# A change to a kernel

A Trainium2 kernel in raw Bass. Each change is traced through the code before it is run; then its result is given, and at the end why.

## The inputs

From the reference program:

~~~python
D_MODEL = 1024
BATCH = 1
SEQ = 256
DEPTH = 1
PLE_DIM = 256
MLA_HEADS = 8
QK_NOPE_DIM = 64
QK_ROPE_DIM = 32
V_HEAD_DIM = 64
Q_LORA_RANK = 384
KV_LORA_RANK = 256
ROPE_THETA = 10000.0
Q_BLOCK = 128
CONV_CHANNELS = 512
CONV_WIDTH = 31
MLA_WIDTH = MLA_HEADS * V_HEAD_DIM
D_MIX = MLA_WIDTH + CONV_CHANNELS
IN_PROJ_DIM = Q_LORA_RANK + KV_LORA_RANK + QK_ROPE_DIM + 2 * CONV_CHANNELS
D_FF = 2816
FFN_CONV_WIDTH = 3
NORM_EPS = 1e-6
DEPTH_2 = 2
CHUNK = 64
N_META = 16
DIFF_HEADS = 4
DIFF_HEAD_DIM = 64
DIFF_V_DIM = 2 * DIFF_HEAD_DIM
FOX_HEADS = 8
FOX_HEAD_DIM = 64
DIFF_QK_W = DIFF_HEADS * 2 * DIFF_HEAD_DIM
DIFF_V_W = DIFF_HEADS * DIFF_V_DIM
FOX_W = FOX_HEADS * FOX_HEAD_DIM
EVEN_IN_W = 2 * DIFF_QK_W + DIFF_V_W + 3 * FOX_W + FOX_HEADS
EVEN_MIX_W = DIFF_V_W + FOX_W
RET_HEADS = 4
RET_QK_DIM = D_MODEL // RET_HEADS
RET_V_DIM = 2 * RET_QK_DIM
RET_QK_W = RET_HEADS * RET_QK_DIM
RET_V_W = RET_HEADS * RET_V_DIM
RET_IN_W = 2 * RET_QK_W + 2 * RET_V_W
def setup_inputs(seed=0):
    out = dict(first_inputs(seed))
    for name, value in second_inputs(seed + 1).items():
        if name != "x":
            out[name + "_2"] = value
    return out
def setup_inputs(seed=0):
    import zlib
    import numpy as np
    out = dict(_drawn_inputs(seed))
    spreads = {}
    factors = {'g_q_a': 4.571,
     'g_kv_a': 3.035,
     'conv_b': 3.192,
     'conv_ln_b': 17.382,
     'ffn_dw_b': 8.0,
     'g_ple': 3.215,
     'diff_lambda_2': 5.55,
     'diff_subln_g_2': 35.53,
     'conv_ln_g': 2.726}
    for name, (base, spread) in spreads.items():
        noise = np.random.default_rng([zlib.crc32(name.encode()), seed]).standard_normal(out[name].shape)
        drawn = base * np.exp(spread * noise) if base else spread * noise
        out[name] = __import__('jax').numpy.asarray(drawn.astype(out[name].dtype))
    for name, factor in factors.items():
        out[name] = (out[name] * factor).astype(out[name].dtype)
    return out
~~~

## The kernel

This version passes the check below. Parts that the changes do not touch are left out, as marked.

~~~python
from contextlib import ExitStack
import numpy as np
import concourse.bass as bass
from concourse import mybir
F32 = mybir.dt.float32
F32R = mybir.dt.float32r
I32 = mybir.dt.int32
ALU = mybir.AluOpType
ACT = mybir.ActivationFunctionType
AX = mybir.AxisListType
P = 128
D = 1024
KD = D // P
N1 = 256
META = 16
N2 = N1 + META
HEADS, NOPE, ROPE, VDIM = 8, 64, 32, 64
QHEAD = NOPE + ROPE
QLORA, KVLORA = 384, 256
CONV_C, TAPS = 512, 31
# ... lines 21 to 25 left out
CHUNK = 64
# ... lines 27 to 32 left out
TOK = [(0, 80), (80, 128), (208, 64)]
SEEN = [80, 208, 272]
CH = 2048
# ... lines 36 to 40 left out
C0, P0, E0, PER = {}, {}, {}, {}
CHUNK_END = []
_p = _e = 0
for _name, _nc, _np in STAGES:
    C0[_name], P0[_name], E0[_name], PER[_name] = len(CHUNK_END), _p, _e, max(1, _nc // _np)
    _n = max(_nc, _np)
    CHUNK_END += [_e + (_n * (j + 1)) // _nc if _name != "kv" else _e + _n for j in range(_nc)]
    _p, _e = _p + _np, _e + _n
CHUNKS = len(CHUNK_END)
assert P0["even_dqk"] % 2 == P0["even_v0"] % 2 == P0["even_fqk"] % 2 == 0
# ... lines 51 to 53 left out
def starts(rows):
    at, out = 0, {}
    for name, n in rows:
        out[name] = at
        at += n
    return out, at
# ... lines 60 to 75 stand in the diff
    def up(self, by=1):
        self.n = self.n + by
        return self.n
def wait(eng, sem, value):
    if not isinstance(value, int) or value > 0:
        eng.wait_ge(sem, value)
# ... lines 82 to 89 left out
def build(nc, a, out):
    with ExitStack() as ctx:
        def sb(name, shape, dt=F32):
            return ctx.enter_context(nc.sbuf_tensor(name, shape, dt))
        def sem(name):
            return ctx.enter_context(nc.semaphore(name))
# ... lines 96 to 98 left out
        xh = sb("xh", [P, KD, N2], F32R)
        xl = sb("xl", [P, KD, N2], F32R)
# ... lines 101 to 110 left out
        lnv = sb("lnv", [P, N2])
# ... lines 112 to 118 left out
        fa = sb("fa", [P, 4, N2])
        ident = sb("ident", [P, P])
        ones = sb("ones", [P, P])
        rot = sb("rot", [QHEAD, QHEAD])
        ones_row = sb("ones_row", [8, N2])
        eps = sb("eps", [P, 3])
# ... lines 125 to 179 left out
        qs = e1("qs", [P, 16, N2], F32R)
        ks = e1("ks", [P, 16, N2], F32R)
        ql = nc.alloc_sbuf_tensor_at("ql", [P, KD, N2], F32R, offset=y_at)
        ve = e1("ve", [P, 3, 1024])
        fg = e1("fg", [8, 4, N2])
        fgs = e1("fgs", [104, N2], F32R)
        sel = e1("sel", [104, 8], F32R)
        alibi = e1("alibi", [P, 4, 3, N2])
        mask2 = e1("mask2", [P, 3, N2])
# ... lines 189 to 195 stand in the diff
        rv = r1("rv", [P, 3, RH * RV])
        rs = r1("rs", [P, 2, 3, N2])
        rsq = r1("rsq", [P, 2, N2])
        r_rstd = r1("r_rstd", [P, N2])
        decay = r1("decay", [P, 4, 3, N2])
        r2 = Arena()
# ... lines 202 to 209 left out
        ps = [ctx.enter_context(nc.psum_tensor(f"ps{b}", [P, 512], F32)) for b in range(8)]
        raw_landed = [sem("raw_landed0"), sem("raw_landed1")]
        w_hi_ready, w_lo_ready = sem("w_hi_ready"), sem("w_lo_ready")
        mm_done = sem("mm_done")
        ident_in, g_in, gates_in, rows1_in, x_in, small_in, const_in, table_in, decay_in, pos_in = sem("ident_in"), sem("g_in"), sem("gates_in"), sem("rows1_in"), sem("x_in"), sem("small_in"), sem("const_in"), sem("table_in"), sem("decay_in"), sem("pos_in")
        set_up, cols_t, cols_ready = sem("set_up"), sem("cols_t"), sem("cols_ready")
        xt_done, meta_done, meta_ready, pt_done, p_hi, p_ready = sem("xt_done"), sem("meta_done"), sem("meta_ready"), sem("pt_done"), sem("p_hi"), sem("p_ready")
        tile_ready, sq_ready, acc_ready, stat_ready, rstd_ready = sem("tile_ready"), sem("sq_ready"), sem("acc_ready"), sem("stat_ready"), sem("rstd_ready")
        mu_ready, var_ready, sub_ready, norm_ready, hn_ready, post_ready, h_ready = (sem(n) for n in ("mu_ready", "var_ready", "sub_ready", "norm_ready", "hn_ready", "post_ready", "h_ready"))
        gb_hi, raw_sub, raw_out, raw_ready = sem("gb_hi"), sem("raw_sub"), sem("raw_out"), sem("raw_ready")
        xh_ready, x_ready = sem("xh_ready"), sem("x_ready")
        dve_chain, act_chain, pool_chain = sem("dve_chain"), sem("act_chain"), sem("pool_chain")
        ang_ready, trig_ready = sem("ang_ready"), sem("trig_ready")
        g_scaled, g_sig, conv_in_ready = sem("g_scaled"), sem("g_sig"), sem("conv_in_ready")
        e_copied, e_ready, conv_step2, conv_mul = sem("e_copied"), sem("e_ready"), sem("conv_step2"), sem("conv_mul")
        conv_step, csq_ready, cstat_ready, cmu_ready, cvar_ready, crstd_ready = sem("conv_step"), sem("csq_ready"), sem("cstat_ready"), sem("cmu_ready"), sem("cvar_ready"), sem("crstd_ready")
        cn_ready, silu_ready, c_hi, c_ready = sem("cn_ready"), sem("silu_ready"), sem("c_hi"), sem("c_ready")
# ... lines 227 to 233 stand in the diff
        sel_ready, cum_ready, cum_hi, cum_lo = (sem(n) for n in ("sel_ready", "cum_ready", "cum_hi", "cum_lo"))
        lam_sum, lam_exp, lam_one, lam_done, lam_ready = (sem(n) for n in ("lam_sum", "lam_exp", "lam_one", "lam_done", "lam_ready"))
        oasq_ready, oastat, oarstd, oan, oa_hi, oa_lo, gain_ready, u_inv = (sem(n) for n in ("oasq_ready", "oastat", "oarstd", "oan", "oa_hi", "oa_lo", "gain_ready", "u_inv"))
        relu_ready = sem("relu_ready")
        rqk_ready, rv_ready, rs_done, rs_ready, ro_done, ro_ready, rsq_ready, rstat, r_rstd_ready, ron_ready = (sem(n) for n in ("rqk_ready", "rv_ready", "rs_done", "rs_ready", "ro_done", "ro_ready", "rsq_ready", "rstat", "r_rstd_ready", "ron_ready"))
        silu2_ready, y_mul, y_hi, y_ready = (sem(n) for n in ("silu2_ready", "y_mul", "y_hi", "y_ready"))
        ot_done, ot_ready, stored = sem("ot_done"), sem("ot_ready"), sem("stored")
# ... lines 241 to 244 left out
        def f32(ap):
            return ap.bitcast(F32)
# ... lines 247 to 250 left out
        ALL, LAST = slice(0, N2), slice(META, N2)
# ... lines 252 to 256 left out
        def _(sp):
# ... lines 258 to 261 left out
            def load(c, slot, first, second):
                wait(sp, w_lo_ready, 2 * (c - 1))
                for dst, src in (first, second):
                    sp.dma_start(dst, src).then_inc(raw_landed[slot], 16)
            def view(slot, kt, n):
                return raw[:, slot, 0:kt * n].rearrange("p (k n) -> p k n", k=kt)
            def rows(w, kt):
                return w.rearrange("(k p) n -> p k n", k=kt)
            def columns(c, slot, w, kt, col, n=256):
                half = (kt + 1) // 2
# ... lines 272 to 340 left out
            for n in range(4):
                half, t = n // 2, n % 2
# ... lines 343 to 347 left out
        def _(pool):
            chain = Count()
            def link(ins):
                ins.then_inc(pool_chain, 1)
                pool.wait_ge(pool_chain, chain.up())
# ... lines 353 to 417 left out
            def twice(i):
                for n in range(4):
# ... lines 420 to 429 left out
                    pool.wait_ge(q_twice, 8 * i + 2 * n + 1)
                    nc.gpsimd.tensor_copy(qs[0:64, at(s0 + 1), :], qs[64:P, at(s0 + 1), :]).then_inc(q_twice, 1)
            repeat(pool, 2, twice)
            def hidden(base, cols):
                def low(m, slot):
                    pool.wait_ge(f_hi, base + m + 1)
                    nc.gpsimd.tensor_tensor(fl[:, at(m), cols], fa[:, slot, cols], f32(fh[:, at(m), cols]), ALU.subtract).then_inc(f_ready, 1)
                def turn(i):
                    for u in range(4):
# ... lines 439 to 441 left out
                        nc.gpsimd.tensor_tensor(fa[:, u, cols], ra[:, u, cols], ra[:, u, cols], ALU.mult).then_inc(f_mul, 1)
# ... lines 443 to 450 left out
            sums(S_LN + 1, y, ALL)
            pool.wait_ge(stat_ready, S_LN + 2)
            pool.dma_start(decay[:], a["c_decay"]).then_inc(decay_in, 16)
            def y_low(i):
                for u in range(4):
                    m = 4 * i + u
                    pool.wait_ge(y_hi, m + 1)
                    nc.gpsimd.tensor_tensor(gl[:, at(m), LAST], fa[:, u, LAST], f32(gh[:, at(m), LAST]), ALU.subtract).then_inc(y_ready, 1)
            repeat(pool, 4, y_low)
            sums(S_LN + 2, y, LAST)
            hidden(FT + FT2, LAST)
            sums(S_LN + 3, y, LAST)
        @block.scalar
        def _(act):
            chain = Count()
            def link(ins):
# ... lines 467 to 480 stand in the diff
            def squares(n, k, src, cols=slice(0, N1)):
                act.wait_ge(*((e_copied, k // 2 + 1) if n == S_E else (tile_ready, TILES[n] + k + 1)))
                wait(act, acc_ready, KD * n + k - 1)
                A(sq[:, k % 2, cols], src, ACT.Square).then_inc(sq_ready, 1)
            def rms(n, width=N1):
                act.wait_ge(stat_ready, n + 1)
                nc.scalar.preload_act_table_set("natural_log_exp_and_others")
                link(A(lnv[:, 0:width], ps[4][:, 0:width], ACT.Ln, bias=eps[:, 0:1], scale=1.0 / D))
                A(rstd[:, n % 3, 0:width], lnv[:, 0:width], ACT.Exp, scale=-0.5).then_inc(rstd_ready, 1)
            def layer_stats(n, j, cols):
                w = size(cols)
                act.wait_ge(stat_ready, n + 1)
                link(A(mu[:, cols], ps[5][:, 0:w], ACT.Copy, scale=-1.0 / D))
                A(musq[:, cols], mu[:, cols], ACT.Square).then_inc(mu_ready, 1)
# ... lines 495 to 497 left out
                A(rstd[:, n % 3, cols], lnv[:, cols], ACT.Exp, scale=-0.5).then_inc(rstd_ready, 1)
            def layer_apply(j, k, cols, dst=None):
                g, b = (col1[:, at(R1AT[name] + KD * j + k)] for name in ("ln_g_2", "ln_b_2"))
                act.wait_ge(norm_ready, KD * j + k + 1)
                A(h[:, at(k), cols], y[:, at(k), cols], ACT.Identity, bias=b, scale=g).then_inc(hn_ready, 1)
                if dst is not None:
                    A(dst[:, at(k), cols], y[:, at(k), cols], ACT.Identity, bias=b, scale=g).then_inc(xh_ready, 1)
# ... lines 505 to 511 left out
            for k in range(KD):
                act.wait_ge(tile_ready, k + 1)
                A(xh[:, k, 0:N1], h[:, k, META:], ACT.Copy, scale=g_col[:, k:k + 1]).then_inc(xh_ready, 1)
# ... lines 515 to 656 left out
            for k in range(KD):
                act.wait_ge(h_ready, k + 1)
                A(xh[:, k, 0:N1], h[:, k, META:], ACT.Copy).then_inc(xh_ready, 1)
            nc.scalar.preload_act_table(ACT.Sigmoid)
            for j in range(4):
                p = P0["ple_gate"] + j
                act.wait_ge(mm_done, E0["ple_gate"] + j + 1)
                for m in range(2):
                    k = 2 * j + m
                    wait(act, h_ready, KD + k - 3 if k >= 4 else 0)
# ... lines 667 to 669 left out
                for m in range(2):
                    k = 2 * j + m
                    act.wait_ge(h_ready, KD + k + 1)
                    A(xrh[:, k, 0:N2], h[:, k, :], ACT.Copy).then_inc(xh_ready, 1)
            def qk_high(c, turn, chunk):
                act.wait_ge(mm_done, CHUNK_END[chunk])
                for m in range(2):
                    s0 = 8 * turn + 2 * (2 * (c % 2) + m)
                    for half in range(2):
                        r = slice(64 * half, 64 * half + 64)
                        ins = A((qs if c % 4 < 2 else ks)[r, s0 + half, :], ps[2 * (c % 2) + m][r, 0:N2], ACT.Copy)
                    ins.then_inc(qk_hi, 1)
            for c in range(4):
                qk_high(c, 0, C0["even_dqk"] + c)
                split_at(C0["even_dqk"] + c + 2)
            nc.scalar.preload_act_table_set("natural_log_exp_and_others")
            act.wait_ge(fz_ready, 1)
            link(A(fg[:, 1, :], fg[:, 0, :], ACT.Abs))
            link(A(fg[:, 2, :], fg[:, 1, :], ACT.Exp, scale=-1.0))
            A(fg[:, 3, :], fg[:, 2, :], ACT.Ln, bias=eps[0:8, 2:3]).then_inc(fl_ready, 1)
            act.wait_ge(cum_ready, 1)
            act.wait_ge(sel_ready, 3)
            for r0 in (0, 64):
# ... lines 693 to 699 stand in the diff
                    n, w = TOK[t][1], SEEN[t]
                    act.wait_ge(u_max, i + 1)
                    if i >= P2:
                        if i - P2 in ORDER:
                            act.wait_ge(u_t_done, ORDER[i - P2] + 1)
                        else:
                            act.wait_ge(u_pn, ORDER[i - P2 + 1] + 1)
                    A(p2[0:n, i % P2, 0:w], s2[0:n, i % 2, 0:w], ACT.Exp, bias=small[0:n, i, 1:2], scale=-1.0,
                      accum_out=small[0:n, i, 2:3]).then_inc(u_exp, 1)
                if i >= T_LAG and i - T_LAG in ORDER:
                    t, diff, hd, m = UNITS[i - T_LAG]
                    o = ORDER[i - T_LAG]
                    nq = TOK[t][1]
                    act.wait_ge(u_t_done, o + 1)
                    wait(act, u_pv, o + 1 - PT2)
                    for b in range(t + 1):
                        kn = TOK[b][1]
                        ins = A(pt2[o % PT2][0:kn, b, 0:nq], ps[6 + o % 2][0:kn, P * b:P * b + nq], ACT.Copy)
                    ins.then_inc(u_pT, 1)
                if i >= V_LAG and i - V_LAG in ORDER:
# ... lines 720 to 756 stand in the diff
                        split_at(C0[name] + per * i + q + 2)
                    if i == 0 and j < 3:
                        raw_columns(j)
                    if j < 3:
                        for k in (2 * i, 2 * i + 1):
                            act.wait_ge(tile_ready, TILES[n] + k + 1)
                            A(xrh[:, k, cols], y[:, k, cols], ACT.Copy, scale=c1("ln_g_2", KD * j + k)).then_inc(xh_ready, 1)
                    for k in (2 * i, 2 * i + 1):
                        squares(n, k, y[:, k, cols], cols)
                    split_at(C0[name] + per * i + per - 1 + 2)
            def ffn_up(name, base, j, cols):
                def turn(i):
                    for u in range(2):
# ... lines 770 to 772 left out
                        for m in range(2):
                            t = 4 * i + 2 * u + m
                            act.wait_ge(raw_ready, base - FT + (16 if j else 0) + t + 1)
                            A(ra[:, 2 * u + m, cols], rw[:, 2 * u + m, cols], ACT.Relu, bias=b_col[:, 2 * u + m:2 * u + m + 1]).then_inc(relu_ready, 1)
# ... lines 777 to 780 left out
                def high(t, slot):
                    act.wait_ge(f_mul, base + t + 1)
                    A(fh[:, at(t), cols], fa[:, slot, cols], ACT.Copy).then_inc(f_hi, 1)
# ... lines 784 to 789 left out
            for c in range(8):
# ... lines 791 to 794 left out
                for m in range(2):
                    slot = 2 * (c % 2) + m
# ... lines 797 to 805 left out
            for hd in range(RH):
                for q in range(4):
                    n = 4 * hd + q
                    act.wait_ge(ro_done, n + 1)
                    A(rqk[:, hd, q, LAST], ps[6 + n % 2][:, 0:N1], ACT.Copy).then_inc(ro_ready, 1)
                    act.wait_ge(ro_ready, n + 1)
                    wait(act, rstat, n - 1)
                    A(rsq[:, n % 2, LAST], rqk[:, hd, q, LAST], ACT.Square).then_inc(rsq_ready, 1)
                act.wait_ge(rstat, 4 * hd + 4)
                wait(act, ron_ready, hd)
                link(A(lnv[:, LAST], ps[hd % 2][:, 0:N1], ACT.Ln, bias=eps[:, 0:1], scale=1.0 / RV))
                A(r_rstd[:, LAST], lnv[:, LAST], ACT.Exp, scale=-0.5).then_inc(r_rstd_ready, 1)
            nc.scalar.preload_act_table(ACT.Silu)
            def ret_gate(i):
                for u in range(2):
                    act.wait_ge(mm_done, E0["ret_g"] + 2 * i + u + 1)
                    for m in range(2):
                        A(ra[:, 2 * u + m, LAST], ps[2 * ((P0["ret_g"] + u) % 2) + m][:, 0:N1], ACT.Silu).then_inc(silu2_ready, 1)
                    split_in("ret_g", i, 2, u)
                    for m in range(2):
                        t = 4 * i + 2 * u + m
                        act.wait_ge(y_mul, t + 1)
                        A(gh[:, at(t), LAST], fa[:, 2 * u + m, LAST], ACT.Copy).then_inc(y_hi, 1)
# ... lines 829 to 833 left out
            for k in range(KD):
                layer_apply(3, k, LAST)
        @block.vector
        def _(dve):
            V = nc.vector
            chain = Count()
# ... lines 840 to 853 stand in the diff
            def x_low(done, k, src, gain=None, dst=(xh, xl), cols=None):
                hi, lo = (v[:, at(k), cols or slice(0, src.shape[-1])] for v in dst)
                dve.wait_ge(xh_ready, done + k + 1)
                if gain is None:
                    V.tensor_tensor(lo, src, f32(hi), ALU.subtract).then_inc(x_ready, 1)
                else:
                    V.scalar_tensor_tensor(lo, src, gain, f32(hi), ALU.mult, ALU.subtract).then_inc(x_ready, 1)
            dve.wait_ge(cols_t, 1)
            V.tensor_copy(g_col[:, :], ps[0][:, 0:KD]).then_inc(cols_ready, 1)
            for k in range(KD):
# ... lines 864 to 867 left out
                if k == 5:
                    split_at(0)
# ... lines 870 to 881 left out
            V.tensor_tensor(pl[:, :, :], ps[6][:, :].rearrange("p (k n) -> p k n", k=2), f32(ph[:, :, :]), ALU.subtract).then_inc(p_ready, 1)
# ... lines 883 to 902 left out
            steps = [(m, tap) for tap in range(TAPS) for m in (0, 1)]
# ... lines 904 to 1107 left out
            def qk_low(c, turn):
                for m in range(2):
                    n = 2 * (c % 2) + m
                    s0 = 8 * turn + 2 * n
                    bank = ps[2 * (c % 2) + m]
# ... lines 1113 to 1119 left out
                    ins.then_inc(qk_ready, 1)
            def value_tiles(dst, b, j, ready):
                for t, (r0, bank, c) in enumerate([(0, b, 0), (0, b, 256), (64, b + 1, 0)]):
                    n = TOK[t][1]
                    V.tensor_copy(dst[0:n, t, at(256 * j, 256)], ps[bank][r0:r0 + n, c:c + 256]).then_inc(ready, 1)
            for c in range(4):
                qk_low(c, 0)
                split_at(C0["even_dqk"] + c + 2)
# ... lines 1128 to 1130 left out
            link(V.scalar_tensor_tensor(fg[:, 1, :], fg[:, 0, :], 0.0, fg[:, 3, :], ALU.min, ALU.subtract))
            link(V.tensor_tensor_scan(fg[:, 2, :], ones_row[:, :], fg[:, 1, :], 0.0, ALU.mult, ALU.add))
            V.tensor_scalar(fg[:, 0, :], fg[:, 2, :], -1.0 / SC2, None, ALU.mult).then_inc(cum_ready, 1)
            dve.wait_ge(cum_hi, 2)
            for r0 in (0, 64):
                V.tensor_tensor(fgs[r0 + 32:r0 + 40, :], fg[:, 0, :], f32(fgs[0:8, :]), ALU.subtract).then_inc(cum_lo, 1)
# ... lines 1137 to 1143 stand in the diff
                    n, w = TOK[t][1], SEEN[t]
                    dve.wait_ge(u_s_done, i + 1)
                    wait(dve, u_exp, i - 1)
                    mask = alibi[0:n, hd, t, 0:w] if diff else mask2[0:n, t, 0:w]
                    V.tensor_tensor_reduce(s2[0:n, i % 2, 0:w], ps[score_bank(i)][0:n, 0:w], mask, -SC2, 3.0e38,
                                           ALU.add, ALU.min, small[0:n, i, 1:2]).then_inc(u_max, 1)
                if 1 <= i <= len(UNITS):
                    u = i - 1
                    t, diff, hd, m = UNITS[u]
                    n, w = TOK[t][1], SEEN[t]
                    pu, inv = p2[0:n, u % P2, 0:w], small[0:n, u, 3:4]
                    dve.wait_ge(u_exp, u + 1)
                    link(V.reciprocal(inv, small[0:n, u, 2:3]))
                    if diff and m == 1:
                        link(V.tensor_tensor(inv, inv, neg_lam[0:n, :], ALU.mult))
                        dve.wait_ge(u_alone, ORDER[u] + 1)
# ... lines 1160 to 1197 stand in the diff
                dve.wait_ge(rstd_ready, n + 1)
            def layer_apply(n, j, k, cols):
                V.tensor_tensor(y[:, at(k), cols], y[:, at(k), cols], mu[:, cols], ALU.add).then_inc(sub_ready, 1)
                dve.wait_ge(sub_ready, KD * j + k + 1)
                V.tensor_tensor(y[:, at(k), cols], y[:, at(k), cols], rstd[:, n % 3, cols], ALU.mult).then_inc(norm_ready, 1)
            def raw_tiles(event, bank, slot, n, done, used, cols):
                w = size(cols)
                dve.wait_ge(mm_done, event)
                wait(dve, raw_ready, done)
                for m in range(2):
                    V.scalar_tensor_tensor(ta[:, m, cols], mu[:, cols], ps[bank + m][:, w:w + 1], ps[bank + m][:, 0:w], ALU.mult, ALU.add).then_inc(raw_sub, 1)
                wait(dve, *used)
                for m in range(2):
                    ins = V.tensor_copy(b_col[:, slot + m:slot + m + 1], ps[bank + m][:, w + 1:w + 2])
                ins.then_inc(raw_out, 1)
                for m in range(2):
                    dve.wait_ge(raw_sub, done + m + 1)
                    V.tensor_tensor(rw[:, slot + m, cols], ta[:, m, cols], rstd[:, n % 3, cols], ALU.mult).then_inc(raw_ready, 1)
# ... lines 1216 to 1243 left out
                    value_tiles(rv, 2 * ((P0["ret_v"] + u) % 2), 2 * i + u, rv_ready)
# ... lines 1245 to 1280 left out
            for n in range(4):
                half, t = n // 2, n % 2
# ... lines 1283 to 1285 left out
        def _(pe):
            T = nc.tensor
            rows_x, rows_q, rows_r, rows_f, rows_g = (xh, xl), (qxh, qxl), (xrh, xrl), (fh, fl), (gh, gl)
            def three(dst, w, x, first, last):
                T.matmul(dst, w[0], x[0], start=first, stop=False)
                T.matmul(dst, w[0], x[1], start=False, stop=False)
                return T.matmul(dst, w[1], x[0], start=False, stop=last)
            def tile(slot, at0, n):
                return whi[:, slot, at0:at0 + n], wlo[:, slot, at0:at0 + n]
            def product(c, slot, outs, x, at_x, cols, kt=KD, k0=0, first=True, last=True, ready=None, order=None):
                order = order or range(kt)
                halves = 0
                for n, k in enumerate(order):
                    half = 1 if (k + 1) * cols <= CH // 2 else 2
                    if half > halves:
                        pe.wait_ge(w_lo_ready, 2 * c + half)
                        halves = half
# ... lines 1303 to 1456 left out
            T.matmul(ps[6][:, 0:1], ones[0:1, :], lam_s[:, 4:5], start=True, stop=True).then_inc(lam_done, 1)
            outputs("mix_out", 2, TOK1, rows_x, mixed, tile_ready, lambda j: TILES[S_MIX] + 2 * j + 2 if not isinstance(j, int) or j >= 0 else 0)
            pe.wait_ge(p_ready, 1)
            pe.wait_ge(w_lo_ready, 2 * (C0["ple"] + 1))
            for j in range(4):
# ... lines 1462 to 1466 left out
                ins.then_inc(mm_done, 1)
# ... lines 1468 to 1470 left out
            outputs("gate_up", FT // 2, TOK1, rows_x, x_from(X_FFN), gv_scaled, lambda j: j + 1, behind=lambda: stat(S_PRE))
            pe.wait_ge(gv_scaled, FT)
            kts = (8, 8, 6)
            for j in range(4):
                pe.wait_ge(tile_ready, TILES[S_FFN] + 2 * j - 2)
                for q, kt in enumerate(kts):
                    c = C0["down"] + 3 * j + q
                    product(c, c % 2, pair("down", j, N1), rows_f, TOK1, 256, kt=kt, k0=8 * q, first=q == 0, last=q == 2,
                            ready=f_from(0) if j == 0 else None).then_inc(mm_done, 1)
                if j == 1:
                    stat(S_E)
# ... lines 1482 to 1521 stand in the diff
                    ins.then_inc(u_t_done, 1)
                if i >= V_LAG and i - V_LAG in ORDER:
# ... lines 1524 to 1546 stand in the diff
            pe.wait_ge(qk_ready, 8)
# ... lines 1548 to 1574 stand in the diff
                        ready=even_mix if j == 0 else None).then_inc(mm_done, 1)
            def raw(cols):
                return slice(cols.start, N2 + 2)
            def mlp(j, layer, x0, raw0, hidden0, cols):
                outputs(f"ffn_up{layer}", FT2 // 4, raw(cols), rows_r, x_from(x0), raw_out,
                        lambda t: raw0 + t + 1 if not isinstance(t, int) or t >= 0 else 0, behind=lambda: stat(S_LN + j, cols))
                pe.wait_ge(raw_out, raw0 + FT2 // 2)
                outputs_deep(f"ffn_down{layer}", S_LN + j + 1, cols, rows_f, FT2, f_from(hidden0))
            mlp(0, 0, X_LN0, 0, FT, ALL)
            raw_from = lambda j: FT2 // 2 + j + 1
            outputs("ret_qk", 2, raw(LAST), rows_r, x_from(X_LN1), raw_out, raw_from, behind=lambda: stat(S_LN + 1, ALL))
            outputs("ret_qk", 2, raw(ALL), rows_r, None, raw_out, raw_from, first=4)
            pe.wait_ge(raw_out, FT2 // 2 + 8)
            pe.wait_ge(x_ready, X_RET + KD)
# ... lines 1589 to 1596 stand in the diff
            pe.wait_ge(rv_ready, 24)
            pe.wait_ge(rqk_ready, 16)
            def ret_scores(hd):
                for st in range(3):
                    u = 3 * hd + st
                    t0, sn = TOK[st]
                    wait(pe, rs_ready, u - 1)
                    tq = max(t0, META)
                    for kt in range(2):
                        ins = T.matmul(ps[4 + u % 2][0:sn, tq:N2], rqk[:, hd, 2 + kt, t0:t0 + sn], rqk[:, hd, kt, tq:N2], start=kt == 0, stop=kt == 1)
                    ins.then_inc(rs_done, 1)
            def ret_stat(n):
                hd = n // 4
                pe.wait_ge(rsq_ready, n + 1)
                wait(pe, r_rstd_ready, hd - 1)
                T.matmul(ps[hd % 2][:, 0:N1], ones[:, :], rsq[:, n % 2, LAST], start=n % 4 == 0, stop=n % 4 == 3).then_inc(rstat, 1)
            ret_scores(0)
            for hd in range(RH):
# ... lines 1615 to 1617 left out
                for q in range(4):
                    n = 4 * hd + q
                    wait(pe, ro_ready, n - 1)
# ... lines 1621 to 1644 left out
def constants():
    c = {"c_ident": np.eye(P)}
    rot = np.zeros((QHEAD, QHEAD))
    half = ROPE // 2
# ... lines 1649 to 1655 left out
    chunk = (pos + CHUNK - META) // CHUNK
    mask2, alibi, decay = np.zeros((P, 3, N2)), np.zeros((P, 4, 3, N2)), np.zeros((P, 4, 3, N2))
    for t, (q0, n) in enumerate(TOK):
# ... lines 1659 to 1661 left out
        for hd in range(4):
# ... lines 1663 to 1680 left out
~~~

## The check

Each version is built for the chip and then run in the instruction-level simulator with its race detector on. The run must end, and the outputs must be finite and agree with the reference within bounds. A version can fail by a data race, a semaphore race, a deadlock, NaN or inf, wrong values, a read of memory that it has not written, or a refusal by the build. The simulator fills memory that was never written with NaN and refuses most reads of bytes that still belong to an earlier tile.

## Change 1, to the kernel above

~~~diff
--- before.py
+++ after.py
@@ -60,16 +60,19 @@
 R1AT, R1N = starts(ROWS1)
 R2AT, R2N = starts(ROWS2)
 UNITS = [(t, True, h, m) for t in (2, 1, 0) for h in range(4) for m in range(2)] + \
-        [(t, False, h, 0) for t in (2, 1, 0) for h in range(8)]
+        [(t, False, h, 0) for h0 in (0, 4) for t in (2, 1, 0) for h in range(h0, h0 + 4)]
 OUTS = [i for i, (t, d, h, m) in enumerate(UNITS) if not d or m == 1]
 ORDER = {i: n for n, i in enumerate(OUTS)}
 T_LAG, V_LAG = 4, 5
-LOW_LAG = 1
+P2, PT2 = 4, 3
 DIFF = 24
-NORM = DIFF + V_LAG
-P2, PT2 = 4, 3
+WITH = [range(4 * c, 4 * c + 4) for c in range(6)] + [range(24, 29), range(29, 36)]
+ALONE = WITH[-1].stop
+EVAC_AT, HI_AT, LO_AT = 0, (1, 2), (2, 3)
+LEAD = 2
+NORM = ALONE
 def score_bank(i):
-    return 4 + i % 2 if i < DIFF else (4, 5, 0)[i % 3]
+    return 4 + i % 2 if i < ALONE else (4, 5, 0, 2)[i % 4]
 class Count:
     def __init__(self, n=0):
         self.n = n
@@ -189,7 +192,7 @@
         s2, p2, oa = ta, ra, rw
         pt2 = [mem.rearrange("p (k n) -> p k n", k=3) for mem in
                (e_mem[:, 4 * N2:4 * N2 + 3 * P], e_mem[:, 4 * N2 + 3 * P:4 * N2 + 6 * P], sq[:, :, :].rearrange("p k n -> p (k n)")[:, 0:3 * P])]
-        oasq = fa
+        oasq, of = fa, y
         r1 = Arena()
         rqk = r1("rqk", [P, RH, 4, N2])
         r2_at = r1.at
@@ -227,7 +230,7 @@
         qkv_ready, sq6_ready, lstat_ready, lrstd_ready, ln_ready, krot_done, krope_ready = sem("qkv_ready"), sem("sq6_ready"), sem("lstat_ready"), sem("lrstd_ready"), sem("ln_ready"), sem("krot_done"), sem("krope_ready")
         q_ready, qrot_done, qrope_ready, k_ready, v_ready = sem("q_ready"), sem("qrot_done"), sem("qrope_ready"), sem("k_ready"), sem("v_ready")
         s_done, max_ready, bias_ready, p_exp, pn_ready, t_done, pT_ready, pv_done, o_hi, o_ready = (sem(n) for n in ("s_done", "max_ready", "bias_ready", "p_exp", "pn_ready", "t_done", "pT_ready", "pv_done", "o_hi", "o_ready"))
-        u_s_done, u_max, u_exp, u_alone, u_pn, u_t_done, u_pT, u_pv, u_ohi, u_o = (sem(n) for n in ("u_s_done", "u_max", "u_exp", "u_alone", "u_pn", "u_t_done", "u_pT", "u_pv", "u_ohi", "u_o"))
+        u_s_done, u_max, u_exp, u_alone, u_pn, u_t_done, u_pT, u_pv, u_out, u_fhi, u_flo = (sem(n) for n in ("u_s_done", "u_max", "u_exp", "u_alone", "u_pn", "u_t_done", "u_pT", "u_pv", "u_out", "u_fhi", "u_flo"))
         gv_scaled, t0_ready, t1_ready, taps_ready, ge_ready, f_mul, f_hi, f_ready = (sem(n) for n in ("gv_scaled", "t0_ready", "t1_ready", "taps_ready", "ge_ready", "f_mul", "f_hi", "f_ready"))
         sig_ready = sem("sig_ready")
         qk_hi, q_twice, qk_ready, ve_ready, fb_done, fz_ready, fl_ready = (sem(n) for n in ("qk_hi", "q_twice", "qk_ready", "ve_ready", "fb_done", "fz_ready", "fl_ready"))
@@ -467,14 +470,14 @@
                 ins.then_inc(act_chain, 1)
                 act.wait_ge(act_chain, chain.up())
             A = nc.scalar.activation
-            def split_hi(slot, use, used):
+            def split_hi(slot, use, used, halves=(0, 1)):
                 act.wait_ge(raw_landed[slot], 32 * (use + 1))
                 wait(act, mm_done, used)
-                for s in range(2):
+                for s in halves:
                     A(whi[:, slot, s * 1024:s * 1024 + 1024], raw[:, slot, s * 1024:s * 1024 + 1024], ACT.Copy).then_inc(w_hi_ready, 1)
-            def split_at(c):
+            def split_at(c, halves=(0, 1)):
                 if c < CHUNKS:
-                    split_hi(c % 2, c // 2, CHUNK_END[c - 2] if c >= 2 else 0)
+                    split_hi(c % 2, c // 2, CHUNK_END[c - 2] if c >= 2 else 0, halves)
             def split_in(name, i, per, k):
                 c = C0[name] + 2 + k
                 split_hi(c % 2, c // 2 + per // 2 * i, CHUNK_END[c - 2] + per * i)
@@ -693,7 +696,7 @@
                 A(fgs[r0:r0 + 8, :], fg[:, 0, :], ACT.Copy).then_inc(cum_hi, 1)
             def even_unit(i):
                 diff_norm(i - NORM)
-                if i == DIFF + 4:
+                if i == ALONE + 4:
                     split_at(C0["even_out"] + 1)
                 if i < len(UNITS):
                     t, diff, hd, m = UNITS[i]
@@ -720,37 +723,40 @@
                     t, diff, hd, m = UNITS[i - V_LAG]
                     o = ORDER[i - V_LAG]
                     q0, nq = TOK[t]
-                    if diff:
-                        act.wait_ge(u_pv, o + 1)
-                        A(oa[:, hd, q0:q0 + nq], ps[6 + o % 2][:, 3 * P:3 * P + nq], ACT.Copy).then_inc(u_ohi, 1)
-                    elif hd % 2 == 1:
-                        g = 12 + (o - 12) // 2
-                        act.wait_ge(u_pv, o + 1)
-                        A(xh[:, 4 + hd // 2, q0:q0 + nq], ps[2 + g % 2][:, 0:nq], ACT.Copy).then_inc(u_ohi, 1)
+                    r = slice(0, P) if diff else slice(64 * (hd % 2), 64 * (hd % 2) + 64)
+                    act.wait_ge(u_pv, o + 1)
+                    A((oa if diff else of)[r, hd if diff else hd // 2, q0:q0 + nq], ps[6 + o % 2][r, 3 * P:3 * P + nq], ACT.Copy).then_inc(u_out, 1)
+                if i == ALONE + 2:
+                    forget_high(0)
+            def forget_high(j):
+                act.wait_ge(u_out, 24 + 12 * j)
+                for k in (2 * j, 2 * j + 1):
+                    A(xh[:, 4 + k, :], of[:, k, :], ACT.Copy).then_inc(u_fhi, 1)
             def diff_norm(n):
-                if n in (0, 2, 4, 6):
-                    hd = n // 2
-                    act.wait_ge(u_ohi, 12)
-                    A(oasq[:, hd, :], oa[:, hd, :], ACT.Square).then_inc(oasq_ready, 1)
-                if n - 2 in (0, 2, 4, 6):
-                    hd = (n - 2) // 2
+                if 0 <= n < 4:
+                    act.wait_ge(u_out, 12)
+                    A(oasq[:, n, :], oa[:, n, :], ACT.Square).then_inc(oasq_ready, 1)
+                if 0 <= n - 2 < 4:
+                    hd = n - 2
                     act.wait_ge(oastat, hd + 1)
                     wait(act, oarstd, hd)
-                    link(A(lnv[:, :], ps[1][:, 0:N2], ACT.Ln, bias=eps[:, 0:1], scale=1.0 / P))
+                    link(A(lnv[:, :], ps[(1, 3)[hd % 2]][:, 0:N2], ACT.Ln, bias=eps[:, 0:1], scale=1.0 / P))
                     A(oasq[:, hd, :], lnv[:, :], ACT.Exp, scale=-0.5).then_inc(oarstd, 1)
-                if n - 5 in (0, 2, 4, 6):
-                    hd = (n - 5) // 2
+                if 0 <= n - 4 < 4:
+                    hd = n - 4
                     act.wait_ge(oan, hd + 1)
                     A(xh[:, hd, :], oa[:, hd, :], ACT.Copy).then_inc(oa_hi, 1)
             for c in range(8):
-                for i in range(3 * c, 3 * c + 3):
+                for k, i in enumerate(WITH[c]):
                     even_unit(i)
-                if 2 <= c < 6:
-                    qk_high(c + 2, 1, C0["even_v0"] + c)
-                if c < 7:
-                    split_at(C0["even_v0"] + c + 2)
-            for i in range(DIFF, len(UNITS) + V_LAG):
+                    if c >= 1 and k == EVAC_AT and 2 <= c - 1 < 6:
+                        qk_high(c + 1, 1, C0["even_v0"] + c - 1)
+                    for half in range(2):
+                        if c >= 1 and k == HI_AT[half]:
+                            split_at(C0["even_v0"] + c + 1, (half,))
+            for i in range(ALONE, len(UNITS) + V_LAG):
                 even_unit(i)
+            forget_high(1)
             def residual(n, name, per, j, cols):
                 for i in range(4):
                     for q in range(per - 1):
@@ -840,14 +846,14 @@
             def link(ins):
                 ins.then_inc(dve_chain, 1)
                 dve.wait_ge(dve_chain, chain.up())
-            def split_lo(c, slot):
-                for s in range(2):
+            def split_lo(c, slot, halves=(0, 1)):
+                for s in halves:
                     dve.wait_ge(w_hi_ready, 2 * c + s + 1)
                     V.tensor_tensor(wlo[:, slot, s * 1024:s * 1024 + 1024], raw[:, slot, s * 1024:s * 1024 + 1024],
                                     f32(whi[:, slot, s * 1024:s * 1024 + 1024]), ALU.subtract).then_inc(w_lo_ready, 1)
-            def split_at(c):
+            def split_at(c, halves=(0, 1)):
                 if c < CHUNKS:
-                    split_lo(c, c % 2)
+                    split_lo(c, c % 2, halves)
             def split_in(name, i, per, k):
                 c = C0[name] + 2 + k
                 split_lo(c + per * i, c % 2)
@@ -1137,7 +1143,7 @@
             dve.wait_ge(table_in, 32)
             def even_unit(i):
                 diff_norm(i - NORM)
-                if i == DIFF + 4:
+                if i == ALONE + 4:
                     split_at(C0["even_out"] + 1)
                 if i < len(UNITS):
                     t, diff, hd, m = UNITS[i]
@@ -1160,38 +1166,42 @@
                         V.scalar_tensor_tensor(pu, pu, inv, p2[0:n, (u - 1) % P2, 0:w], ALU.mult, ALU.add).then_inc(u_pn, 1)
                     else:
                         V.tensor_scalar(pu, pu, inv, None, ALU.mult).then_inc(u_alone if diff else u_pn, 1)
-                if i >= V_LAG + LOW_LAG:
-                    t, diff, hd, m = UNITS[i - V_LAG - LOW_LAG]
-                    if not diff and hd % 2 == 1:
-                        g = 12 + (ORDER[i - V_LAG - LOW_LAG] - 12) // 2
-                        q0, nq = TOK[t]
-                        dve.wait_ge(u_ohi, g + 1)
-                        V.tensor_tensor(xl[:, 4 + hd // 2, q0:q0 + nq], ps[2 + g % 2][:, 0:nq], f32(xh[:, 4 + hd // 2, q0:q0 + nq]),
-                                        ALU.subtract).then_inc(u_o, 1)
+                if i == ALONE + 3:
+                    forget_low(0)
+            def forget_low(j):
+                for k in (2 * j, 2 * j + 1):
+                    dve.wait_ge(u_fhi, k + 1)
+                    V.tensor_tensor(xl[:, 4 + k, :], of[:, k, :], f32(xh[:, 4 + k, :]), ALU.subtract).then_inc(u_flo, 1)
             sub_gain = small[:, 63, 0:1]
             V.tensor_scalar(sub_gain, c2("diff_subln_g_2", 0), 1.0 - LAM_INIT, None, ALU.mult).then_inc(gain_ready, 1)
             def diff_norm(n):
-                if n - 3 in (0, 2, 4, 6):
-                    hd = (n - 3) // 2
+                if 0 <= n - 3 < 4:
+                    hd = n - 3
                     dve.wait_ge(gain_ready, 1)
                     dve.wait_ge(oarstd, hd + 1)
                     V.scalar_tensor_tensor(oa[:, hd, :], oa[:, hd, :], sub_gain, oasq[:, hd, :], ALU.mult, ALU.mult).then_inc(oan, 1)
-                if n - 6 in (0, 2, 4, 6):
-                    hd = (n - 6) // 2
+                if 0 <= n - 5 < 4:
+                    hd = n - 5
                     dve.wait_ge(oa_hi, hd + 1)
                     V.tensor_tensor(xl[:, hd, :], oa[:, hd, :], f32(xh[:, hd, :]), ALU.subtract).then_inc(oa_lo, 1)
-            for c in range(8):
-                for i in range(3 * c, 3 * c + 3):
-                    even_unit(i)
+            def evacuate(c):
                 if 2 <= c < 6:
                     qk_low(c + 2, 1)
                 else:
                     dve.wait_ge(mm_done, CHUNK_END[C0["even_v0"] + c])
                     value_tiles(ve, 2 * (c % 2), c if c < 2 else c - 4, ve_ready)
-                if c < 7:
-                    split_at(C0["even_v0"] + c + 2)
-            for i in range(DIFF, len(UNITS) + V_LAG + LOW_LAG):
+            for c in range(8):
+                for k, i in enumerate(WITH[c]):
+                    even_unit(i)
+                    if c >= 1 and k == EVAC_AT:
+                        evacuate(c - 1)
+                    for half in range(2):
+                        if c >= 1 and k == LO_AT[half]:
+                            split_at(C0["even_v0"] + c + 1, (half,))
+            evacuate(7)
+            for i in range(ALONE, len(UNITS) + V_LAG):
                 even_unit(i)
+            forget_low(1)
             def layer_var(n, j, cols):
                 dve.wait_ge(mu_ready, j + 1)
                 V.scalar_tensor_tensor(var[:, cols], ps[4][:, 0:size(cols)], 1.0 / D, musq[:, cols], ALU.mult, ALU.subtract).then_inc(var_ready, 1)
@@ -1482,40 +1492,53 @@
             stat(S_FFN)
             outputs("ple_gate", 2, TOK1, rows_x, x_from(X_PLE), sig_ready, lambda j: 2 * j + 2)
             outputs("even_dqk", 2, ALL, rows_r, x_from(X_B), qk_ready, lambda j: 2 * j + 2)
-            def value_products(slot, b, x):
-                for q0, bank, c in ((0, b, 0), (TOK[1][0], b, 256), (N2 - P, b + 1, 0)):
+            def value_products(c, slot, b, x):
+                for q0, bank, c0 in ((0, b, 0), (TOK[1][0], b, 256), (N2 - P, b + 1, 0)):
                     for k in range(KD):
-                        ins = three(ps[bank][:, c:c + 256], [v[:, k, q0:q0 + P] for v in x], tile(slot, 256 * k, 256), k == 0, k == KD - 1)
-                    yield ins
+                        if q0 == 0 and k % 4 == 0:
+                            pe.wait_ge(w_lo_ready, 2 * c + 1 + k // 4)
+                        yield three(ps[bank][:, c0:c0 + 256], [v[:, k, q0:q0 + P] for v in x], tile(slot, 256 * k, 256), k == 0, k == KD - 1)
+            def qk_products(c, slot, b, x):
+                for k in range(KD):
+                    if k % 4 == 0:
+                        pe.wait_ge(w_lo_ready, 2 * c + 1 + k // 4)
+                    for m in range(2):
+                        yield three(ps[b + m][:, 0:N2], tile(slot, 256 * k + P * m, P), [v[:, k, ALL] for v in x], k == 0, k == KD - 1)
             pe.wait_ge(gates_in, 32)
             for k in range(KD):
                 ins = T.matmul(ps[7][0:8, 0:N2], wf[:, k, :], h[:, k, :], start=k == 0, stop=k == KD - 1)
             ins.then_inc(fb_done, 1)
-            def even_unit(i):
+            def scores(i):
+                t, diff, hd, m = UNITS[i]
+                (q0, n), w = TOK[t], SEEN[t]
                 if i == DIFF:
                     pe.wait_ge(qk_ready, 16)
                     pe.wait_ge(q_twice, 16)
-                if i == DIFF + 2:
+                    pe.wait_ge(cum_lo, 2)
+                if i == ALONE + 2:
                     pe.wait_ge(ve_ready, 12)
-                if i < len(UNITS):
-                    t, diff, hd, m = UNITS[i]
-                    (q0, n), w = TOK[t], SEEN[t]
-                    wait(pe, u_max, i - 1 if i < DIFF + 2 else i - 2)
-                    s = ps[score_bank(i)][0:n, 0:w]
-                    unit = 2 * hd + m if diff else 8 + hd
-                    r = slice(64 * (unit % 2), 64 * (unit % 2) + 64)
-                    T.matmul(s, qs[:, unit, q0:q0 + n], ks[:, unit, 0:w], start=True, stop=False)
-                    ins = T.matmul(s, ql[r, unit // 2, q0:q0 + n], ks[r, unit, 0:w], start=False, stop=diff)
-                    if not diff:
-                        pe.wait_ge(cum_lo, 2)
-                        rows = slice(r.start, r.start + 40)
-                        ins = T.matmul(s, sel[rows, hd:hd + 1].broadcast_to([40, n]), fgs[rows, 0:w], start=False, stop=True)
-                    ins.then_inc(u_s_done, 1)
+                wait(pe, u_max, i - 1 if i < ALONE + 2 else i - 3)
+                s = ps[score_bank(i)][0:n, 0:w]
+                unit = 2 * hd + m if diff else 8 + hd
+                r = slice(64 * (unit % 2), 64 * (unit % 2) + 64)
+                T.matmul(s, qs[:, unit, q0:q0 + n], ks[:, unit, 0:w], start=True, stop=False)
+                ins = T.matmul(s, ql[r, unit // 2, q0:q0 + n], ks[r, unit, 0:w], start=False, stop=diff)
+                if not diff:
+                    rows = slice(r.start, r.start + 40)
+                    ins = T.matmul(s, sel[rows, hd:hd + 1].broadcast_to([40, n]), fgs[rows, 0:w], start=False, stop=True)
+                ins.then_inc(u_s_done, 1)
+            def even_unit(i):
+                ahead = 0 if i < ALONE else LEAD
+                if i == ALONE:
+                    for lead in range(LEAD):
+                        scores(i + lead)
+                if i + ahead < len(UNITS):
+                    scores(i + ahead)
                 if i >= T_LAG and i - T_LAG in ORDER:
                     t, o = UNITS[i - T_LAG][0], ORDER[i - T_LAG]
                     nq = TOK[t][1]
                     pe.wait_ge(u_pn, o + 1)
-                    wait(pe, u_ohi if o < 14 else u_pT, o - 1)
+                    wait(pe, u_out, o - 1)
                     for b in range(t + 1):
                         k0, kn = TOK[b]
                         ins = T.transpose(ps[6 + o % 2][0:kn, P * b:P * b + nq], p2[0:nq, (i - T_LAG) % P2, k0:k0 + kn], ident[0:nq, 0:nq])
@@ -1524,23 +1547,23 @@
                     t, diff, hd, m = UNITS[i - V_LAG]
                     o, nq = ORDER[i - V_LAG], TOK[UNITS[i - V_LAG][0]][1]
                     pe.wait_ge(u_pT, o + 1)
+                    if o in VALUES:
+                        pe.wait_ge(ve_ready, VALUES[o])
                     if diff:
-                        dst, v0, vn = ps[6 + o % 2][:, 3 * P:3 * P + nq], P * hd, P
-                        if o == 0:
-                            pe.wait_ge(ve_ready, 6)
+                        r, v0, vn = slice(0, P), P * hd, P
                     else:
-                        g, v0, vn = 12 + (o - 12) // 2, 512 + 64 * hd, 64
-                        dst = ps[2 + g % 2][64 * (hd % 2):64 * (hd % 2) + 64, 0:nq]
-                        wait(pe, u_o, g - 13)
+                        r, v0, vn = slice(64 * (hd % 2), 64 * (hd % 2) + 64), 512 + 64 * hd, 64
+                    dst = ps[6 + o % 2][r, 3 * P:3 * P + nq]
                     for b in range(t + 1):
                         kn = TOK[b][1]
                         ins = T.matmul(dst, ve[0:kn, b, v0:v0 + vn], pt2[o % PT2][0:kn, b, 0:nq], start=b == 0, stop=b == t)
                     ins.then_inc(u_pv, 1)
-                n = i - NORM - 1
-                if n in (0, 2, 4, 6):
-                    pe.wait_ge(oasq_ready, n // 2 + 1)
-                    wait(pe, oarstd, n // 2)
-                    T.matmul(ps[1][:, 0:N2], ones[:, :], oasq[:, n // 2, :], start=True, stop=True).then_inc(oastat, 1)
+                hd = i - NORM - 1
+                if 0 <= hd < 4:
+                    pe.wait_ge(oasq_ready, hd + 1)
+                    wait(pe, oarstd, hd - 1)
+                    T.matmul(ps[(1, 3)[hd % 2]][:, 0:N2], ones[:, :], oasq[:, hd, :], start=True, stop=True).then_inc(oastat, 1)
+            VALUES = {0: 3, 2: 6, 12: 9, 24: 12}
             freed = [(qk_ready, 6), (qk_ready, 8), (ve_ready, 3), (ve_ready, 6), (qk_ready, 10), (qk_ready, 12), (qk_ready, 14), (qk_ready, 16)]
             pe.wait_ge(fz_ready, 1)
             pe.wait_ge(q_twice, 8)
@@ -1548,27 +1571,19 @@
             for c in range(8):
                 chunk = C0["even_v0"] + c
                 pe.wait_ge(*freed[c])
-                if 2 <= c < 6:
-                    for k in range(KD):
-                        pe.wait_ge(w_lo_ready, 2 * chunk + 1 + k // 4)
-                        for m in range(2):
-                            ins = three(ps[2 * (c % 2) + m][:, 0:N2], tile(chunk % 2, 256 * k + P * m, P), [v[:, k, ALL] for v in rows_r], k == 0, k == KD - 1)
-                        if k == KD - 1:
-                            ins.then_inc(mm_done, 1)
-                        if k in (2, 5, 7):
-                            even_unit(3 * c + (2, 5, 7).index(k))
-                else:
-                    pe.wait_ge(w_lo_ready, 2 * (chunk + 1))
-                    for t, ins in enumerate(value_products(chunk % 2, 2 * (c % 2), rows_r)):
-                        if t == 2:
-                            ins.then_inc(mm_done, 1)
-                        even_unit(3 * c + t)
-            for i in range(DIFF, len(UNITS) + V_LAG):
+                steps, products = (2 * KD, qk_products) if 2 <= c < 6 else (3 * KD, value_products)
+                for n, ins in enumerate(products(chunk, chunk % 2, 2 * (c % 2), rows_r)):
+                    if n + 1 == steps:
+                        ins.then_inc(mm_done, 1)
+                    for k, i in enumerate(WITH[c]):
+                        if n + 1 == steps * (k + 1) // len(WITH[c]):
+                            even_unit(i)
+            for i in range(ALONE, len(UNITS) + V_LAG):
                 even_unit(i)
             pe.wait_ge(u_max, len(UNITS))
             pe.wait_ge(oarstd, 4)
             def even_mix(k):
-                pe.wait_ge(oa_lo, k + 1) if k < 4 else pe.wait_ge(u_o, 12)
+                pe.wait_ge(oa_lo, k + 1) if k < 4 else pe.wait_ge(u_flo, k - 3)
             for j in range(4):
                 wait(pe, tile_ready, TILES[S_LN] + 2 * (j - 1) if j >= 2 else 0)
                 product(C0["even_out"] + j, (C0["even_out"] + j) % 2, pair("even_out", j, N2), rows_x, ALL, 256,
@@ -1589,8 +1604,7 @@
             def ret_values(i):
                 for u in range(2):
                     wait(pe, rv_ready, 3 * (2 * i + u - 1))
-                    pe.wait_ge(w_lo_ready, 2 * (C0["ret_v"] + 2 * i + u + 1))
-                    for ins in value_products((C0["ret_v"] + u) % 2, 2 * ((P0["ret_v"] + u) % 2), rows_x):
+                    for ins in value_products(C0["ret_v"] + 2 * i + u, (C0["ret_v"] + u) % 2, 2 * ((P0["ret_v"] + u) % 2), rows_x):
                         pass
                     ins.then_inc(mm_done, 1)
             repeat(pe, 4, ret_values)
~~~

### Trace

1. Hunks in order.
 - Constants: fox units reordered into heads 0–3 then 4–7. `WITH` deals units to eight chunks, `ALONE` = 36, `LEAD` = 2, and `score_bank` uses banks 4, 5, then 4, 5, 0, 2.
 - `of = y`; semaphores `u_out`, `u_fhi`, `u_flo` replace `u_ohi`, `u_o`.
 - ACT and DVE splits gain `halves`.
 - ACT: outputs copied from banks 6/7, columns 384 up, to `oa` or `of`; `forget_high`; `diff_norm` steps by one, using banks 1 and 3; the chunk loop is re-timed.
 - DVE: `forget_low`, `evacuate`, the same re-timing.
 - PE: generators with the `w_lo_ready` waits inside, `scores`, `VALUES`, `even_mix` on `u_flo`, and `ret_values` with the new generator.

2. Units and chunks. `WITH` is 0–3, 4–7, 8–11, 12–15, 16–19, 20–23, then 24–28, then 29–35. Diff has 3·4·2 = 24 units, outputs o = 0..11; fox 24..47 gives o = 12..35. `forget_high(0)` wants `u_out` 24, which is units 24..35, heads 0–3 and so `of` tiles 0 and 1. The count agrees, and `forget_high(1)` wants 36.

3. Does `of` destroy live data? `ql` is placed with `offset=y_at`. If that is where `y` lies, `of` tiles 0–3 cover `ql` tiles 0–3. Those are read as `ql[r, unit // 2, ...]` with diff units 0–7 only; fox reads tiles 4–7. The first `of` write waits `u_pv` ≥ 13, a PE increment issued after score 23. The Trainium skill says matmuls complete in program order, so the reads are over.

4. Score banks. Unit 36 takes bank 4, last used by 34, and waits `u_max` 35. Unit 38 takes bank 0 and waits `ve_ready` 12, so chunk 6's values are out. Unit 40 takes bank 4 after 36 and waits `u_max` 37, exactly unit 36's. Stats in banks 1 and 3 begin in PE `even_unit(37)`, after `scores(38)` has met `ve_ready` 12. No overlap remains there.

5. Banks 6 and 7. The transpose for o waits `u_out` ≥ o−1, so output o−2 of that bank has been copied, and its PV before that. For unit 25, o = 13 needs `u_out` 12, given by ACT `even_unit(28)`; PE asks at 29. PV writes columns 384..384+nq, at most 512, within the bank. The order holds.

6. Weight halves. In group c ≥ 1, ACT does chunk `even_v0 + c + 1` at k = 1, 2 and DVE at k = 2, 3. ACT waits for `mm_done` of chunk c−1, which PE finished before group c. For c = 1 that is chunk 2, and chunk 1 came from the last `even_dqk` split. For c = 7 it is `even_out` 0. `w_hi_ready` is still met at 2c+s+1, so the halves line up.

7. `VALUES`. o = 0 is unit 1, PV at i = 6, wanting `ve_ready` 3. DVE gives it in `evacuate(0)` after `even_unit(4)`, needing only `mm_done` of chunk 0. o = 2 is unit 5, PV at i = 10, wanting 6, given after unit 8. o = 12 is PV at i = 29, wanting 9, given by `evacuate(6)` after DVE `even_unit(29)`. That one needs `u_s_done` 30, which PE issues before its PV, and `u_exp` 29, which needs transpose 24 from PE unit 28. These waits can be met.

8. Evacuation of the qk chunks. Each `qk_low` call increments `qk_ready` once per m, so twice, as `lambda j: 2 * j + 2` also assumes. Four calls in turn 0 make 8. `evacuate(2)`, `(3)`, `(4)`, `(5)` make 10, 12, 14, 16, matching `freed`. With `EVAC_AT` = 0, `evacuate(c - 1)` stands after the first `even_unit` of group c:
 - group 3: after unit 12, reaching 10;
 - group 4: after unit 16, reaching 12;
 - group 5: after unit 20, reaching 14;
 - group 6: after unit 24, reaching 16.
 PE chunk 4 wants 10, chunk 5 wants 12, chunk 6 wants 14: all reachable.

9. Does unit 24 need anything from `evacuate(5)`? PE chunk 6 has 24 steps over 5 units, so `even_unit(24)` is called at step 24·1//5 = 4. As `ahead` is 0, it calls `scores(24)`, and there `if i == DIFF:` meets `pe.wait_ge(qk_ready, 16)`. At this point `qk_ready` is 14. The missing two come from `qk_low(7, 1)`, in DVE's `evacuate(5)`.
 DVE in group 6 runs `even_unit(24)` first, with `dve.wait_ge(u_s_done, i + 1)`, that is 25. `u_s_done` rises once per `scores` call; units 0..23 give 24, and the 25th is the matmul PE has not issued. DVE's queue is in order, so `evacuate(5)` is never reached.

10. Could another engine break the ring? ACT in group 6 also runs `even_unit(24)` before `qk_high(7, 1, C0["even_v0"] + 5)`, and its exp waits `u_max` 25, which DVE increments only after `u_s_done` 25. So `qk_hi` for that chunk is not issued either. The printed `qk_ready` increment is only in `qk_low`; the hidden lines 1113–1119 are inside that function, before its increment. Pool touches `q_twice`, not `qk_ready`, in what is printed. Before the change, `qk_low(7, 1)` followed units 15..17 in group 5, well ahead of unit 24. The ring is PE on DVE's evacuation, DVE on PE's score 24, ACT behind DVE, on every schedule.

11. Remaining places. `forget_low(0)` at DVE unit 39 waits `u_fhi` 1 and 2 from ACT unit 38, which needs output 35, copied at ACT unit 40 (35 + `V_LAG` = 40). ACT would issue `forget_high(0)` in `even_unit(38)`, before the copies of units 34 and 35 in its own `even_unit(39)` and `(40)`. At 38 the copy just done is unit 33, o = 21, so `u_out` is 22 and `act.wait_ge(u_out, 24)` would block ACT on its own later increments. This is a second ring, met later. `ret_values` passes chunk `C0["ret_v"] + 2 * i + u`, whose final wait, 2c+2, equals the removed one.

12. Weighing. Both faults are certain waits, independent of timing. The first is reached at unit 24, the second at unit 38. Nothing earlier shows a race or a bad read. The forecast is a deadlock, with PE on `qk_ready` 16 and DVE on `u_s_done` 25.

Verdict before the run: it deadlocks (chance of passing: 3 in 100).

### Result

The version deadlocked.

~~~text
DeadlockException: Deadlock detected!
simulate(): machine quiescent with 5 timeline(s) still parked — deadlock:
  Core 0: DVE waits for PE, PE waits for DVE.
  The program has branches, so an instruction said to be still to come may never run.
  Core 0: DVE is stuck at I-5063 (EventSemaphore, just before kernel.py:1154): u_s_done (Sem186) is 24 and must be >= 25. PE I-9102 (Matmult, kernel.py:1528) would add 1, but comes 4 instructions after I-9098, where PE is stuck; 23 more instructions would add to it.
  Core 0: PE is stuck at I-9098 (EventSemaphore, just before kernel.py:1524): qk_ready (Sem208) is 14 and must be >= 16. DVE I-5074 (TensorTensor, kernel.py:1125) would add 1, but comes 8 instructions after I-5063, where DVE is stuck; 1 more instruction would add to it.
  Core 0: SP is stuck at I-318 (DMACopy, kernel.py:268): w_lo_ready (Sem103) is 128 and must be >= 130. DVE I-5093 (TensorTensor, kernel.py:852) would add 1, but comes 21 instructions after I-5063, where DVE is stuck; 137 more instructions would add to it.
  Core 0: PL is stuck at I-1160 (EventSemaphore, just before kernel.py:368): sq_ready (Sem125) is 40 and must be >= 41. ACT I-2886 (Activation, kernel.py:487) would add 1, but comes 194 instructions after I-2589, where ACT is stuck; 31 more instructions would add to it.
  Core 0: ACT is stuck at I-2589 (EventSemaphore, just before kernel.py:710): u_max (Sem187) is 24 and must be >= 25. DVE I-12906 (ISA, kernel.py:1154) would add 1, but comes 2 instructions after I-5063, where DVE is stuck; 23 more instructions would add to it.
~~~

## Trying a fix

Steps 9 and 10 found this: PE's `qk_ready` 14 of 16 and DVE's `u_s_done` 24 of 25 are that ring, ACT's `u_max` 24 hangs on it. Repair: evacuate before each group's first unit on both engines. Step 11's ring needs `forget_high` at unit 40, `forget_low` at 41.

~~~diff
--- before.py
+++ after.py
@@ -727,5 +727,5 @@
                     act.wait_ge(u_pv, o + 1)
                     A((oa if diff else of)[r, hd if diff else hd // 2, q0:q0 + nq], ps[6 + o % 2][r, 3 * P:3 * P + nq], ACT.Copy).then_inc(u_out, 1)
-                if i == ALONE + 2:
+                if i == ALONE + 4:
                     forget_high(0)
             def forget_high(j):
@@ -749,7 +749,7 @@
             for c in range(8):
                 for k, i in enumerate(WITH[c]):
-                    even_unit(i)
                     if c >= 1 and k == EVAC_AT and 2 <= c - 1 < 6:
                         qk_high(c + 1, 1, C0["even_v0"] + c - 1)
+                    even_unit(i)
                     for half in range(2):
                         if c >= 1 and k == HI_AT[half]:
@@ -1167,5 +1167,5 @@
                     else:
                         V.tensor_scalar(pu, pu, inv, None, ALU.mult).then_inc(u_alone if diff else u_pn, 1)
-                if i == ALONE + 3:
+                if i == ALONE + 5:
                     forget_low(0)
             def forget_low(j):
@@ -1193,7 +1193,7 @@
             for c in range(8):
                 for k, i in enumerate(WITH[c]):
-                    even_unit(i)
                     if c >= 1 and k == EVAC_AT:
                         evacuate(c - 1)
+                    even_unit(i)
                     for half in range(2):
                         if c >= 1 and k == LO_AT[half]:
~~~

PE raises `mm_done` for a chunk before that group's last unit, so the earlier evacuations wait on nothing later; `evacuate(5)` brings `qk_ready` to 16 before DVE asks for score 24. At ACT unit 40 output 35 is already copied, so `u_out` is 24, and that unit needs DVE only through unit 40. The remaining risk is a left-out line or a hidden overlap of `of` with live data. Chance of passing: 83 in 100.

The patched version passed the check.

The run confirms the four hunks together: the first ring is gone, and the second, which no run had shown, did not appear. Neither pair was tested alone, nor was the patched version run on a chip. The patch cures the fault. It gives up the slot after each group's first unit for evacuations; only group 6 had the ring, so elsewhere it goes further than the ring needed. That ACT had to move with DVE there rests on `qk_low` waiting for `qk_hi`, a wait that is not printed.

## Why change 1 failed

The deciding rule comes from the code and the message: a wait cannot be met by an increment that, on an in-order queue, stands behind another wait depending on the first. An engine's wait on its own later increments is the same fault alone. Before the change, `qk_low(7, 1)` came in group 5 itself, after units 15 to 17.

A chip would hang too: the Trainium skill gives VectorE a strict FIFO queue and lists unsatisfiable semaphore waits as a cause of hangs.

The trace in hindsight. The forecast was right, and step 9 decided it. Step 10 went by the printed lines for the increments of `qk_ready`; the message settles it, naming a DVE instruction and counting one more as the only increments to come.

In step 11, as in the try, "output 35" is the output of unit 35, o = 23, which brings `u_out` to 24. The second ring of step 11 holds against the code, but no run stopped there. The patched version does not have it, since `ALONE + 4` is 40, the unit in which ACT copies unit 35 just before `forget_high(0)`. Step 3 rested on the left-out `y_at`.

To carry over. When a re-timing moves an increment behind a wait on the same in-order engine, follow what that wait depends on, on every engine, and compare each threshold on the moved semaphore with the count reached before the wait. Do the same for a flush placed at a fixed unit whose wait counts copies issued later on the same queue.
